# A change to a kernel

A Trainium2 kernel in Tile. Each change is traced through the code before it is run; then its result is given, and at the end why.

## The inputs

From the reference program:

~~~python
D_MODEL = 1024
BATCH = 1
SEQ = 256
DEPTH = 2
N_EVEN = (DEPTH + 1) // 2
N_ODD = DEPTH // 2
EPS = 1e-6
CHUNK = 128
A_WIDTH = D_MODEL // 2
A_GROUPS = 4
A_HD = A_WIDTH // A_GROUPS
B_WIDTH = D_MODEL // 2
POOL_WINDOWS = (2, 4, 8, 16)
B_GROUPS = len(POOL_WINDOWS)
B_HD = B_WIDTH // B_GROUPS
E_IN = 2 * A_WIDTH + B_WIDTH
E_OUT = A_WIDTH + B_WIDTH
C_WIDTH = D_MODEL // 2
CONV_W = 3
MLA_HEADS = 4
Q_LORA = 256
KV_LORA = 256
QK_NOPE = 128
QK_ROPE = 64
QK_HD = QK_NOPE + QK_ROPE
V_HD = 128
ROPE_THETA = 10000.0
Q_BLOCK = 128
O_IN = 3 * C_WIDTH + Q_LORA + KV_LORA + QK_ROPE
O_OUT = C_WIDTH + MLA_HEADS * V_HD
D_FF = 2816
N_EXPERTS = 8
TOP_K = 2
D_FF_EXPERT = 3584
kernel_name = "hybrid_gmlp_pool_conv_mla_moe_adaln"
_drawn_inputs = setup_inputs
def setup_inputs(seed: int = 0) -> dict:
    key = jax.random.key(seed)
    keys = jax.random.split(key, 40)
    ctr = [0]
    def nrm(shape, scale):
        k = keys[ctr[0]]
        ctr[0] += 1
        return jax.random.normal(k, shape, jnp.float32) * scale
    def gain(shape):
        return 1.0 + nrm(shape, 0.1)
    D = D_MODEL
    return {
        "x": nrm((BATCH, SEQ, D), 1.0),
        "c": nrm((BATCH, D), 1.0),
        "positions": jnp.broadcast_to(jnp.arange(SEQ, dtype=jnp.int32), (BATCH, SEQ)),
        "norm_mix_w": gain((DEPTH, D)),
        "norm_ffn_w": gain((DEPTH, D)),
        "ada_w": nrm((DEPTH, D, 6 * D), D ** -0.5),
        "ada_b": nrm((DEPTH, 6 * D), 0.02),
        "e_w_in": nrm((N_EVEN, D, E_IN), D ** -0.5),
        "a_ln_w": gain((N_EVEN, A_WIDTH)),
        "a_ln_b": nrm((N_EVEN, A_WIDTH), 0.02),
        "a_w_s": nrm((N_EVEN, A_GROUPS, CHUNK, CHUNK), CHUNK ** -0.5),
        "a_b_s": gain((N_EVEN, A_GROUPS, CHUNK)),
        "b_w_grp": nrm((N_EVEN, B_GROUPS, B_HD, B_HD), B_HD ** -0.5),
        "b_scale": gain((N_EVEN, B_WIDTH)),
        "e_w_out": nrm((N_EVEN, E_OUT, D), E_OUT ** -0.5),
        "ffn_w_gu": nrm((N_EVEN, D, 2 * D_FF), D ** -0.5),
        "ffn_w_down": nrm((N_EVEN, D_FF, D), D_FF ** -0.5),
        "o_w_in": nrm((N_ODD, D, O_IN), D ** -0.5),
        "c_conv_w": nrm((N_ODD, CONV_W, C_WIDTH), CONV_W ** -0.5),
        "q_a_norm": gain((N_ODD, Q_LORA)),
        "w_uq": nrm((N_ODD, Q_LORA, MLA_HEADS * QK_HD), Q_LORA ** -0.5),
        "kv_norm": gain((N_ODD, KV_LORA)),
        "w_ukv": nrm((N_ODD, KV_LORA, MLA_HEADS * (QK_NOPE + V_HD)), KV_LORA ** -0.5),
        "q_norm_w": gain((N_ODD, QK_HD)),
        "k_norm_w": gain((N_ODD, QK_HD)),
        "o_w_out": nrm((N_ODD, O_OUT, D), O_OUT ** -0.5),
        "router_w": nrm((N_ODD, D, N_EXPERTS), D ** -0.5),
        "moe_w_gu": nrm((N_ODD, N_EXPERTS, D, 2 * D_FF_EXPERT), D ** -0.5),
        "moe_w_down": nrm((N_ODD, N_EXPERTS, D_FF_EXPERT, D), D_FF_EXPERT ** -0.5),
    }
def setup_inputs(seed=0):
    import zlib
    import numpy as np
    out = dict(_drawn_inputs(seed))
    spreads = {}
    factors = {'a_ln_b': 3.388, 'q_a_norm': 3.818, 'q_norm_w': 4.895, 'k_norm_w': 5.889}
    for name, (base, spread) in spreads.items():
        noise = np.random.default_rng([zlib.crc32(name.encode()), seed]).standard_normal(out[name].shape)
        drawn = base * np.exp(spread * noise) if base else spread * noise
        out[name] = __import__('jax').numpy.asarray(drawn.astype(out[name].dtype))
    for name, factor in factors.items():
        out[name] = (out[name] * factor).astype(out[name].dtype)
    return out
~~~

## The kernel

This version passes the check below. Parts that the changes do not touch are left out, as marked.

~~~python
from contextlib import ExitStack
import concourse.bass as bass
import concourse.tile as tile
from concourse import mybir
from concourse._compat import with_exitstack
F32 = mybir.dt.float32
F32R = mybir.dt.float32r
BF16 = mybir.dt.bfloat16
I32 = mybir.dt.int32
U32 = mybir.dt.uint32
AF = mybir.ActivationFunctionType
OP = mybir.AluOpType
AX = mybir.AxisListType
PSUM = bass.MemoryType.PSUM
D = 1024
S = 256
KD = 8
DFF = 2816
NE = 8
EFF = 3584
EPS = 1e-6
CH = 2048
RING = 5
RING2 = 7
HB, LB = 6, 5
NJ = DFF // 128
K_NM, K_NF, K_AB, K_BS, K_CV, K_QA, K_KV = 0, 16, 32, 128, 132, 144, 146
K_QW, K_KW = 148, 149
RANKS = (7, 3, 0, 4, 1, 5, 2, 6)
CAPS = (128, 64, 128, 64, 128, 64, 128, 64)
# ... lines 31 to 34 left out
def trunk_kernel(ctx, tc, x_in, c_in, pos_in, cols_in, rows_in,
                 ws_in, wgrp_in, router_in, ada_in, ein_vp, ein_u, eout, fgu, fdn,
                 oin_q, oin_c, uq_in, ukv_in, oout, mgu, mdn, out):
    nc = tc.nc
    vec, act, pe, gp, sp = nc.vector, nc.scalar, nc.tensor, nc.gpsimd, nc.sync
    per = ctx.enter_context(tc.tile_pool(name="per", bufs=1))
    ring = ctx.enter_context(tc.tile_pool(name="ring", bufs=RING))
    hl = ctx.enter_context(tc.tile_pool(name="hl", bufs=3))
    psA = ctx.enter_context(tc.tile_pool(name="psA", bufs=4, space=PSUM))
    psB = ctx.enter_context(tc.tile_pool(name="psB", bufs=2, space=PSUM))
    psT = ctx.enter_context(tc.tile_pool(name="psT", bufs=2, space=PSUM))
    dense = ctx.enter_context(ExitStack())
    wide = dense.enter_context(tc.tile_pool(name="wide", bufs=1))
    acols = dense.enter_context(tc.tile_pool(name="acols", bufs=1))
    xnp = dense.enter_context(tc.tile_pool(name="xnp", bufs=2))
    adp = dense.enter_context(tc.tile_pool(name="adp", bufs=2))
    class Phase:
        def __init__(self, name, side="left", **bufs):
            self.cm, self.bufs = tc.tile_pool(name=name, bufs=1, side=side, reuse_waits="tile"), bufs
        def __enter__(self):
            self.p = self.cm.__enter__()
            return self
        def __exit__(self, *a):
            return self.cm.__exit__(*a)
        def tile(self, shape, dt, tag=None, name=None):
            return self.p.tile(shape, dt, tag=tag or name, name=name, bufs=self.bufs.get(tag, 2 if tag else 1))
    uid = [0]
    def nm(s):
        uid[0] += 1
        return f"{s}_{uid[0]}"
    rings, loads = [ring], [0]
    def load(src, f):
        loads[0] += 1
        t = rings[loads[0] % len(rings)].tile([128, CH], F32, tag="raw", name=nm("raw"))
        sp.dma_start(t[:, :f], src)
        return t
    def split(src, f):
# ... lines 72 to 88 stand in the diff
            h.copy(q, raw)
        return h
    def low_part(raw, h):
        l = Halves("L", LB, 2 * h.f)
        for q in range(2):
            l.less(q, raw, h)
        return l
    def split_raw(raw, f):
        h = high_part(raw, f)
        return h, low_part(raw, h)
    def psa(n="pa"):
        return psA.tile([128, 512], F32, tag="A", name=nm(n))
    def psb(n="pb"):
        return psB.tile([128, 512], F32, tag="B", name=nm(n))
    def pst(n="pt"):
        return psT.tile([128, 512], F32, tag="T", name=nm(n))
    cact = wide.tile([128, D], F32, tag="w4", name="cact")
    sp.dma_start(cact[0:1, :], c_in)
    cols = wide.tile([128, NCOLS], F32, name="cols")
    sp.dma_start(cols, cols_in)
    xs = []
    for i in range(2):
        t = per.tile([128, D], F32, name=f"x{i}")
        sp.dma_start(t, x_in[i * 128:(i + 1) * 128, :])
        xs.append(t)
    ident = per.tile([128, 128], F32, name="ident")
    iota = per.tile([128, 128], F32, name="iota")
    ones = wide.tile([128, 128], F32, name="ones")
    cmask = wide.tile([128, 256], F32, name="cmask")
    qkrow = wide.tile([128, 160], F32, name="qkrow")
    pos = per.tile([128, 2], I32, name="pos")
    router = wide.tile([128, KD, NE], F32, name="router")
    upper = wide.tile([128, 128], F32, name="upper")
    invf = qkrow[:, 128:160]
    gp.iota(iota, pattern=[[1, 128]], base=0, channel_multiplier=0, allow_small_or_imprecise_dtypes=True)
    dist = wide.tile([128, 128], F32, name="dist")
    gp.iota(dist, pattern=[[1, 128]], base=0, channel_multiplier=-1, allow_small_or_imprecise_dtypes=True)
    vec.tensor_scalar(ident, dist, 0.0, None, op0=OP.is_equal)
    vec.tensor_scalar(upper, dist, 0.0, None, op0=OP.is_ge)
# ... lines 128 to 132 left out
    with Phase("crow") as pool:
        crow = pool.tile([1, D], F32, name="crow")
# ... lines 135 to 137 left out
    def scale_col(layer, part, wcol, q):
        a = acols.tile([128, 2], F32, tag="acol", name=nm("acol"), bufs=8)
        j = part * 8 + q * 2
        vec.scalar_tensor_tensor(a, mods[:, layer, j:j + 2], 1.0, cols[:, wcol + q * 2:wcol + q * 2 + 2], OP.add, OP.mult)
        return a
    def gate_rows(pool, layer, part):
        return gate_copy(pool, [gate_row(layer, part, n, pst()) for n in range(2)])
    def gate_copy(pool, rows):
        g = pool.tile([128, D], F32, tag="w4", name=nm("grow"))
        for n in range(2):
            act.copy(g[:, n * 512:(n + 1) * 512], rows[n])
        return g
    def gate_row(layer, part, n, ps):
        for q in range(4):
            j = part * 8 + n * 4 + q
            pe.transpose(ps[:, q * 128:(q + 1) * 128], mods[:, layer, j:j + 1].to_broadcast([128, 128]), ident)
        return ps
    cosn = wide.tile([128, 2, 2, 32], F32, name="cosn")
# ... lines 156 to 162 left out
        kk = sm.tile([128, 2, 32], F32, name="kk")
# ... lines 164 to 176 left out
    def normed():
        res = []
        for i in range(2):
            ss = sm.tile([128, 4], F32, tag="ss", name=nm("ss"))
            for n in range(2):
                sq = adp.tile([128, 512], BF16, tag="junk", name=nm("sq"))
                act.activation(sq, xs[i][:, n * 512:(n + 1) * 512], AF.Square, scale=1.0 / 32.0, accum_out=ss[:, n:n + 1])
            vec.scalar_tensor_tensor(ss[:, 2:3], ss[:, 0:1], EPS, ss[:, 1:2], OP.add, OP.add)
            gp.tensor_tensor(ss[:, 3:4], ss[:, 2:3], nhalf[:, 0:1], OP.pow)
            xn = xnp.tile([128, D], F32, tag="xn", name=nm("xn"))
            vec.tensor_scalar(xn, xs[i], ss[:, 3:4], None, op0=OP.mult)
            res.append(xn)
        return res
    class HT:
        def __init__(self, pool, xn, layer, ffn, split_it=True):
            self.pool, self.xn, self.layer, self.split = pool, xn, layer, split_it
            self.sc, self.sh = (4, 3) if ffn else (1, 0)
            self.ps, self.out = {}, {}
            self.w = (K_NF if ffn else K_NM) + layer * 8
            if split_it:
                self.H = pool.tile([128, KD, S], F32R, tag="w8", name=nm("hH"))
                self.L = pool.tile([128, KD, S], F32R, tag="w8", name=nm("hL"))
            else:
                self.full = pool.tile([128, KD, S], F32, tag="w8", name=nm("hF"))
        def flip(self, q, tiles=(0, 1), bank=pst):
            if 0 in tiles:
                self.ps[q] = bank()
            ps = self.ps[q]
            for i in tiles:
                for kk in range(2):
                    k = q * 2 + kk
                    pe.transpose(ps[:, kk * 256 + i * 128:kk * 256 + (i + 1) * 128],
                                 self.xn[i][:, k * 128:(k + 1) * 128], ident)
        def evac(self, q, on_act=False, ac=None):
            ac = ac or scale_col(self.layer, self.sc, self.w, q)
            ps = self.ps.pop(q)
            sl = slice(q * 2, q * 2 + 2)
            dst = self.pool.tile([128, 2, S], F32, tag="w2", name=nm("hf")) if self.split else self.full[:, sl, :]
# ... lines 215 to 221 left out
            if self.split:
                act.copy(self.H[:, sl, :], dst)
            self.out[q] = dst
        def low(self, q, eng):
            sl = slice(q * 2, q * 2 + 2)
            eng.tensor_tensor(self.L[:, sl, :], self.out.pop(q), self.H[:, sl, :].bitcast(F32), OP.subtract)
    def mm3_b(outs, ks, xH, xL, wH, wL, first, last, by_tile=False):
        tiles = list(enumerate(outs))
# ... lines 230 to 242 left out
    def wcols(w, k0, kw, bounds):
        return lambda k, n: w[:, (k - k0) * kw + bounds[n][0]:(k - k0) * kw + bounds[n][1]]
# ... lines 245 to 250 left out
    def store_hl(dH, dL, full, eng=vec):
        act.copy(dH, full)
        eng.tensor_tensor(dL, full, dH.bitcast(F32), OP.subtract)
    class Close:
        def __init__(self, pool, outs, parts, g):
            self.pool, self.outs, self.parts, self.g = pool, outs, parts, g
            self.ss = [per.tile([128, 4], F32, tag="ss", name=nm("ss"), bufs=2) for _ in range(2)]
# ... lines 258 to 267 left out
        def add(self, i, n):
            sl = slice(n * 512, (n + 1) * 512)
            t = self.pool.tile([128, 512], F32, tag="w2", name=nm("res"))
# ... lines 271 to 283 left out
        def scaled(self, i, xn):
            for n in range(2):
                sl = slice(n * 512, (n + 1) * 512)
# ... lines 287 to 304 left out
        ps = pst()
        pe.matmul(ps[:, :NE], ones, shs, start=True, stop=True)
        act.copy(shR, ps[:, :NE])
    class Route:
        def __init__(self, lgp, ss):
            self.lgp, self.ss = lgp, ss
            t = lambda n, w, dt=F32: per.tile([128, 2, w], dt, name=n)
            self.stat = per.tile([128, 8, NE], F32, name="stat")
            self.posn, self.mask, self.gates = (self.stat[:, 2 * n:2 * n + 2, :] for n in range(3))
            self.count = self.stat[:, 6, :]
            self.lg, self.l2, self.m1, self.m2 = t("lg", NE), t("l2", NE), t("m1", 8), t("m2", 8)
            self.i1, self.i2, self.f, self.d = t("i1", 8, U32), t("i2", 8, U32), t("f", 2), t("d", 4)
            self.oh1, self.oh2, self.maskb = t("oh1", NE), t("oh2", NE), t("maskb", NE, BF16)
        def top2(self, i, between=None):
# ... lines 319 to 332 left out
        def place(self, i):
            maskb = self.maskb[:, i, :]
            ps = psb("ps")
            pe.matmul(ps[:, 0:8], strict, maskb, start=True, stop=(i == 0))
            if i:
                pe.matmul(ps[:, 0:8], onesb, self.maskb[:, 0, :], start=False, stop=True)
            vec.tensor_copy(self.posn[:, i, :], ps[:, 0:8])
        def rest(self, pool, ranks, caps):
# ... lines 341 to 354 left out
            stat, pl = self.stat, lambda *w: pool.tile([128, *w], F32, name=nm("pl"))
# ... lines 356 to 364 left out
            prod, placed = pool.tile([128, 8, NE, NE], F32, tag="w2", name="prod"), pl(8, NE)
# ... lines 366 to 368 left out
            index = pool.tile([128, NE], I32, name="index")
            vec.tensor_copy(index, placed[:, 7, :])
            above, most = pl(NE), pl(2)
            over = pool.tile([128, 1], I32, name="over")
# ... lines 373 to 412 left out
    place = {key: n for n, key in enumerate(order)}
# ... lines 414 to 428 left out
    def ada(l, p, q):
        half, end = ada_steps(l, p, q)
# ... lines 431 to 433 left out
    def ada_steps(l, p, q):
        raw, _ = raw_of("ada", l, p, q)
        j = p * 8 + q * 2
        def half(a):
            junk = adp.tile([128, D], BF16, tag="junk", name=nm("junk"))
            vec.scalar_tensor_tensor(junk, raw[:, a * D:(a + 1) * D], 1.0, cact, OP.mult, OP.mult,
                                     accum_out=mods[:, l, j + a:j + a + 1])
        return half, lambda: ada_bias(l, j)
    def ada_bias(l, j):
        lo = K_AB + l * 48 + j
        vec.tensor_tensor(mods[:, l, j:j + 2], mods[:, l, j:j + 2], cols[:, lo:lo + 2], OP.add)
    BD = [(0, 512), (512, 1024)]
    with Phase("mix0", w8=5, w4=5, w2=6) as pool:
        sm = pool
# ... lines 448 to 451 left out
        wsT = pool.tile([128, 4, 128], F32, tag="w2", name="wsT")
        wgrp = pool.tile([128, 4, 128], F32, tag="w2", name="wgrp")
# ... lines 454 to 472 left out
        hand = ctx.enter_context(ExitStack())
        hand.enter_context(tc.manual_schedule(engines=MAN | {mybir.EngineType.Pool}))
# ... lines 475 to 479 left out
        for q in range(4):
# ... lines 481 to 485 left out
            w, _ = raw_of("vp", q)
# ... lines 487 to 499 left out
        def gate_u(c):
            w, _ = raw_of("u", c)
# ... lines 502 to 518 left out
        for i in range(2):
            v = vs[i]
            st = sm.tile([128, 6], F32, tag="bn", name=nm("bn"))
# ... lines 522 to 568 left out
        for g2 in range(2):
            sl = slice(g2 * 2, g2 * 2 + 2)
# ... lines 571 to 577 left out
        grow = gate_rows(pool, 0, 2)
# ... lines 579 to 581 left out
        hand.enter_context(tc.manual_schedule(engines=MAN | {mybir.EngineType.Pool}))
        mm3_b(outs, *eo_part(2, we[0]), True, False)
        ada(0, 4, 0)
        r0, _ = raw_of("eo", 0)
# ... lines 586 to 591 left out
        r1, _ = raw_of("eo", 1)
# ... lines 593 to 607 left out
        half, end = ada_steps(0, 3, 2)
        half(0)
        cl0.rstd(0)
        raw = [raw_of(*steps[0])[0]]
        H_ = [Halves("H", HB, CH)]
        L_ = [Halves("L", LB, CH)]
# ... lines 614 to 633 left out
        sm = pool
# ... lines 635 to 649 left out
        ws = {0: (H_[0], L_[0]), 1: split_of(*steps[1])}
        outs = [[psa() for _ in range(2)] for _ in range(2)]
        acts, parts = {}, []
# ... lines 653 to 690 left out
                sg = sm.tile([128, S], F32, tag="sg", name=nm("sg"))
# ... lines 692 to 720 left out
        hand.enter_context(tc.manual_schedule(engines=MAN | {mybir.EngineType.Pool}))
# ... lines 722 to 742 left out
    with Phase("mix1_late", w4=3, w2=2) as late, ExitStack() as early:
        sm = pool = early.enter_context(Phase("mix1", side="right", w8=2, w4=2, w2=7, cg=1, z=1, sq=1, cv=1, cb=1))
# ... lines 745 to 756 left out
            hf[i, half] = full = pool.tile([128, 4, 128], F32, tag="w2", name=nm("hf"))
# ... lines 758 to 765 left out
        def lat_split(i, half, m):
            at = slice(half * 4, half * 4 + 4), slice(i * 128, (i + 1) * 128)
# ... lines 768 to 783 left out
        grows = [gate_row(1, 2, n, psb()) for n in range(2)]
# ... lines 785 to 810 left out
        grow = gate_copy(late, grows)
# ... lines 812 to 814 left out
        cl = [pool.tile([128, 512], F32, tag="w2", name=nm("cl")) for _ in range(2)]
# ... lines 816 to 819 left out
        cqT = [pool.tile([128, 2, S], F32R, tag="w2", name=f"cqT{q}") for q in range(4)]
        for q in range(2):
# ... lines 822 to 826 left out
            full = pool.tile([128, 2, S], F32, tag="w2", name=nm("cf"))
# ... lines 828 to 835 left out
        def conv_mm(c, w):
            wh, wl = w
# ... lines 838 to 880 left out
        vec.tensor_scalar(lmv, lss, EPS, None, op0=OP.add)
# ... lines 882 to 884 left out
        SMS = 192.0 ** -0.5
# ... lines 886 to 933 left out
        mm3_b(ov, (0, 1), toks(cqT[2]), toks(cqT[3]), wcols(w[0], 0, D, BD), wcols(w[1], 0, D, BD), True, True, by_tile=True)
# ... lines 935 to 940 left out
        _, rq = head_rstd(ssn, None, 0, SMS)
# ... lines 942 to 1010 left out
        def scores(h2, i):
# ... lines 1012 to 1020 left out
            sc = sm.tile([128, 2, S], F32, tag="w2", name=nm("sc"))
# ... lines 1022 to 1025 left out
            sums = sm.tile([128, 2], F32, tag="sums", name=nm("sums"))
# ... lines 1027 to 1029 left out
        def weights(i, sv, sums):
            nk = (i + 1) * 128
            vec.reciprocal(sums, sums)
            for hh in range(2):
                vec.tensor_scalar(sv[:, hh], sv[:, hh], sums[:, hh:hh + 1], None, op0=OP.mult)
            pp = pst()
            for hh in range(2):
                for s_ in range(i + 1):
                    pe.transpose(pp[:, hh * nk + s_ * 128:hh * nk + (s_ + 1) * 128], sv[:, hh, s_ * 128:(s_ + 1) * 128], ident)
            prT = sm.tile([128, 512], F32, tag="w2", name=nm("prT"))
            act.copy(prT[:, :2 * nk], pp[:, :2 * nk])
            return prT
# ... lines 1042 to 1077 left out
        sm = pool = late
# ... lines 1079 to 1081 left out
        def flip(i, n):
# ... lines 1083 to 1088 left out
            else:
                if n == 0 or i == 1:
                    xT["wide"] = wide.tile([128, D], F32, tag="w4", name=nm("xT"))
# ... lines 1092 to 1100 left out
        route = Route(lgp, cl_.ss)
        first = [load(mgu[0, 0, c].rearrange("p k n -> p (k n)"), CH) for c in range(3)]
        firstH, firstL = [[Halves(t, b, CH) for n in range(3)] for t, b in (("H", HB), ("L", LB))]
        def high(n, q):
            firstH[n].copy(q, first[n])
        def low(n, q, eng=gp):
            firstL[n].less(q, first[n], firstH[n], eng)
        keep = ctx.enter_context(Phase("keep", side="right", raw=RING2))
# ... lines 1109 to 1111 left out
        xnH, xnL = (keep.tile([128, 2, D], F32R, name=f"xn{n}") for n in "HL")
        def normed_high(i, lo=0, hi=D):
            act.activation(xnH[:, i, lo:hi], xs[i][:, lo:hi], AF.Copy, scale=cl_.ss[i][:, 3:4])
        def normed_low(i, lo=0, hi=D):
            vec.scalar_tensor_tensor(xnL[:, i, lo:hi], xs[i][:, lo:hi], cl_.ss[i][:, 3:4],
                                     xnH[:, i, lo:hi].bitcast(F32), OP.mult, OP.subtract)
        hand = ctx.enter_context(ExitStack())
        hand.enter_context(tc.manual_schedule(engines=MAN | {mybir.EngineType.Pool}))
# ... lines 1120 to 1123 left out
        high(0, 0)
        high(0, 1)
# ... lines 1126 to 1129 left out
        low(0, 0)
        normed_high(0, 0, 512)
        flip(0, 0)
        normed_high(0, 512, D)
        flip(0, 1)
# ... lines 1135 to 1137 left out
        normed_low(0, 0, 512)
        normed_low(0, 512, D)
        high(1, 0)
        flip(1, 0)
        high(1, 1)
        low(0, 1)
# ... lines 1144 to 1146 left out
        flip(1, 1)
        cl_.square(1, 1)
        route.top2(0, lambda: cl_.rstd(1))
        use(1, 0)
        use(1, 1)
        low(1, 0)
        low(1, 1)
        normed_high(1, 0, 512)
        normed_high(1, 512, D)
        high(2, 0)
        high(2, 1)
        low(2, 0)
        early.close()
    dense.close()
    extra = ctx.enter_context(Phase("extra", side="right", raw=1))
    rings.insert(2 + RING2, extra)
    stat = route.stat
    shcol = mods[:, 1, 24:32]
    with Phase("experts", w4=1, w2=2, aTL=1, hgH=1, hgL=1, hgS=1, P=1, PT=3) as pool:
        sm = pool
        iota2 = pool.tile([128, 128], F32, name="iota2")
        ranks, caps = pool.tile([128, NE], F32, name="ranks"), pool.tile([128, 2 * NE], F32, name="caps")
        for half in range(2):
            gp.iota(iota2[:, half * 64:half * 64 + 64], pattern=[[1, 64]], base=0, channel_multiplier=0,
                    allow_small_or_imprecise_dtypes=True)
        for n in range(NE):
            gp.memset(ranks[:, n:n + 1], float(RANKS[n]))
            for s_ in range(2):
                gp.memset(caps[:, s_ * NE + n:s_ * NE + n + 1], float(CAPS[n] + 128 * s_))
        class Gather:
            def __init__(self, slots, cap, step, on_act=False):
                self.slots, self.cap, self.step, self.on_act = slots, cap, step, on_act
                self.P = pool.tile([128, 2, 128], F32R, tag="P", name=nm("P"))
                self.PT = pool.tile([128, S], F32R if cap == 128 else F32, tag="PT", name=nm("PT"))
                if cap == 128:
                    self.H = pool.tile([128, KD, 128], F32R, tag="hgH", name=nm("hgH"))
                    self.L = pool.tile([128, KD, 128], F32R, tag="hgL", name=nm("hgL"))
                else:
                    self.full = pool.tile([128, KD, 64], F32, tag="hgS", name=nm("hgS"))
                self.got = {}
            def rows(self, i):
                vec.tensor_scalar(self.P[:, i, :], iota if self.cap == 128 else iota2,
                                  self.slots[0][i], self.slots[1][i], op0=OP.is_equal, op1=OP.mult)
            def pick(self, n):
                self.got[n] = ps = pst()
                w = self.cap
                for kk in range(self.step):
                    k = n * self.step + kk
                    for m, (src, i) in enumerate(((xnH, 0), (xnH, 1), (xnL, 0), (xnL, 1))):
                        pe.matmul(ps[:, kk * w:(kk + 1) * w], src[:, i, k * 128:(k + 1) * 128], self.P[:, i, :w],
                                  start=(m == 0), stop=(m == 3))
            def part(self, n):
                ps, w = self.got.pop(n), self.cap
                if w == 128:
                    fl = sm.tile([128, self.step, w], F32, tag="w2", name=nm("hgf"))
                for kk in range(self.step):
                    k = n * self.step + kk
                    o = ps[:, kk * w:(kk + 1) * w]
                    to = fl[:, kk, :] if w == 128 else self.full[:, k, :]
                    if self.on_act:
                        act.activation(to, o, AF.Identity, bias=shcol[:, k:k + 1], scale=acolf[:, k:k + 1])
                    else:
                        vec.tensor_scalar(to, o, acolf[:, k:k + 1], shcol[:, k:k + 1], op0=OP.mult, op1=OP.add)
                if w == 128:
                    at = slice(n * self.step, (n + 1) * self.step)
                    store_hl(self.H[:, at, :], self.L[:, at, :], fl)
            def back(self):
                ps = pst()
                for i in range(2):
                    pe.transpose(ps[:, i * 128:(i + 1) * 128], self.P[:, i, :].bitcast(F32), ident)
                act.copy(self.PT, ps[:, :256])
            def all(self):
                self.rows(0)
                self.rows(1)
                for n in range(KD // self.step):
                    self.pick(n)
                    self.part(n)
                self.back()
                return self
        def expert(w, e, j, c):
            if isinstance(e, int):
                return w[e, j, c].rearrange("p k n -> p (k n)")
            return w[bass.ds(e, 1), j, c].rearrange("o p k n -> p (o k n)")
        def up_chunk(gu, c, w, g_):
            mm3_b([gu], (c * 2, c * 2 + 1), lambda k, i: g_.H[:, k, :], lambda k, i: g_.L[:, k, :],
                  wcols(w[0], c * 2, D, BD), wcols(w[1], c * 2, D, BD), c == 0, c == 3)
        def up(e, j, g_):
            gu = psa("g"), psa("u")
            for c in range(4):
                up_chunk(gu, c, split(expert(mgu, e, j, c), CH), g_)
            return gu
        def gated(g, u):
            sg = sm.tile([128, 512], F32, tag="w2", name=nm("msg"))
            act.activation(sg, g, AF.Silu)
            vec.tensor_tensor(sg, sg, u, OP.mult)
            return sg
        def flip(sg):
            ps = pst()
            for q in range(4):
                pe.transpose(ps[:, q * 128:(q + 1) * 128], sg[:, q * 128:(q + 1) * 128], ident)
            aH = pool.tile([128, 4, 128], F32R, tag="aTH", name=nm("aTH"))
            aL = pool.tile([128, 4, 128], F32R, tag="aTL", name=nm("aTL"))
            pv = ps.rearrange("p (q t) -> p q t", q=4)
# ... lines 1250 to 1286 stand in the diff
            vec.tensor_tensor(sg, sg, u, OP.mult)
            return sg
        def flip2(sg):
            ps = pst()
            for q in range(2):
                pe.transpose(ps[:, q * 128:(q + 1) * 128], sg[:, q * 128:(q + 1) * 128], ident)
# ... lines 1293 to 1308 stand in the diff
                    pe.matmul(ps[h], g_.PT[HALF[h], i * 128:(i + 1) * 128], og[HALF[h]], start=True, stop=True)
                for h in range(2):
                    sl = slice(h * 512, (h + 1) * 512)
                    vec.scalar_tensor_tensor(xs[i][:, sl], ps[h], gcol[i], xs[i][:, sl], OP.mult, OP.add)
                    if last:
                        sp.dma_start(out[i * 128:(i + 1) * 128, sl], xs[i][:, sl])
        def slots_of(t, p):
            return [t[:, i, p:p + 1] for i in range(2)], [t[:, 2 + i, p:p + 1] for i in range(2)]
# ... lines 1317 to 1398 stand in the diff
                oh = sm.tile([128, 2 * NE], F32, tag="oh", name="oh")
                vec.tensor_scalar(oh, iota[:, :2 * NE], most[:, 0:1], None, op0=OP.is_equal)
                vec.tensor_scalar(most[:, 0:1], most[:, 0:1], 1.0, None, op0=OP.add)
                pick = sm.tile([128, 16], F32, tag="pick", name="pick")
                jk = sm.tile([128, 2 * NE], F32, tag="jk", name="jk")
                oh2 = oh.rearrange("p (s n) -> p s n", s=2)
                for n in range(8):
                    vec.scalar_tensor_tensor(jk.rearrange("p (s n) -> p s n", s=2),
                                             placed[:, n, None, :].to_broadcast([128, 2, NE]), 1.0, oh2,
                                             OP.mult, OP.mult, accum_out=pick[:, n:n + 1])
                vec.scalar_tensor_tensor(jk, caps, 1.0, oh, OP.mult, OP.mult, accum_out=pick[:, 8:9])
                more = sm.tile([128, 2], I32, tag="more", name="more")
                vec.tensor_tensor(more[:, 0:1], pick[:, 6:7], pick[:, 8:9], OP.is_gt)
                vec.tensor_copy(more[:, 1:2], pick[:, 7:8])
                with tc.If(nc.values_load(more[0:1, 0:1], min_val=0, max_val=1) > 0):
                    e = nc.values_load(more[0:1, 1:2], engines=[mybir.EngineType.SP], min_val=0, max_val=NE - 1)
                    pc = [pick[:, n:n + 1] for n in range(6)]
                    vec.tensor_tensor(pick[:, 0:2], pick[:, 0:2], pick[:, 8:9].to_broadcast([128, 2]), OP.subtract)
# ... lines 1417 to 1424 stand in the diff
    import concourse.bacc as _bacc
    from concourse.bass_utils import run_bass_kernel_spmd as _run
    I = {k: np.asarray(v) for k, v in inputs.items()}
    cc = np.ascontiguousarray
    def colpack(v):
        return v.reshape(-1, 128).T
    cols = np.concatenate([colpack(I["norm_mix_w"]), colpack(I["norm_ffn_w"]), colpack(I["ada_b"]),
                           colpack(I["b_scale"]), colpack(I["c_conv_w"]), colpack(I["q_a_norm"]),
                           colpack(I["kv_norm"]), I["q_norm_w"][:, :128].T, I["k_norm_w"][:, :128].T],
                          axis=1)
    rows = np.concatenate([I["a_ln_w"].ravel(), I["a_ln_b"].ravel(), I["a_b_s"].ravel(),
                           np.concatenate([1.0 / np.minimum(np.arange(1, 129), w) for w in (2, 4, 8, 16)]).astype(np.float32),
                           I["q_norm_w"][0, 128:], I["k_norm_w"][0, 128:],
                           (10000.0 ** (-np.arange(0, 64, 2, dtype=np.float64) / 64)).astype(np.float32)])[None]
    ein = I["e_w_in"][0].reshape(8, 128, 1536)
    vp = ein[:, :, 512:].reshape(4, 2, 128, 1024).transpose(0, 2, 1, 3)
# ... lines 1441 to 1448 left out
    arrays = {
        "x": I["x"][0], "c": I["c"], "pos": I["positions"][0].reshape(2, 128).T,
        "cols": cols, "rows": rows,
        "ws": I["a_w_s"][0].transpose(2, 0, 1), "wgrp": I["b_w_grp"][0].transpose(1, 0, 2),
# ... lines 1453 to 1461 left out
        "mgu": I["moe_w_gu"][0].reshape(8, 4, 2, 128, 2, 7, 512).transpose(0, 5, 1, 3, 2, 4, 6).reshape(8, 7, 4, 128, 2, 1024),
        "mdn": I["moe_w_down"][0].reshape(8, 7, 2, 2, 128, 1024).transpose(0, 1, 2, 4, 3, 5),
# ... lines 1464 to 1466 left out
    for name, a in arrays.items():
        a = cc(a)
        ins[f"in_{name}"] = a
        args.append(nc.dram_tensor(f"in_{name}", a.shape, mybir.dt.from_np(a.dtype), kind="ExternalInput").ap())
    args.append(nc.dram_tensor("out_0", (S, D), F32, kind="ExternalOutput").ap())
# ... lines 1472 to 1474 left out
    return r.results[0]["out_0"].reshape(1, S, D)
~~~

## The check

Each version is built for the chip and then run in the instruction-level simulator with its race detector on. The run must end, and the outputs must be finite and agree with the reference within bounds. A version can fail by a data race, a semaphore race, a deadlock, NaN or inf, wrong values, a read of memory that it has not written, or a refusal by the build. The simulator fills memory that was never written with NaN and refuses most reads of bytes that still belong to an earlier tile. Tile gives a tile its slot at its first write; tiles of one tag take their slots in the order in which the code first writes them, while other ready work may be reordered; a deadlock over slots is found when the kernel is built.

## Change 1, to the kernel above

~~~diff
--- before.py
+++ after.py
@@ -72,17 +72,20 @@
         return split_raw(load(src, f), f)
     class Halves:
         def __init__(self, tag, bufs, f):
-            self.f = f // 2
-            self.t = [hl.tile([128, CH // 2], F32R, tag=tag, name=nm(tag), bufs=bufs) for _ in range(2)]
+            self.f, self.t, self.tag, self.bufs = f // 2, [], tag, bufs
+        def to(self, q):
+            assert q == len(self.t)
+            self.t.append(hl.tile([128, CH // 2], F32R, tag=self.tag, name=nm(self.tag), bufs=self.bufs))
+            return self.half(q)
         def __getitem__(self, at):
             half, lo = divmod(at[1].start, self.f)
             return self.t[half][:, lo:lo + at[1].stop - at[1].start]
         def half(self, q):
             return self.t[q][:, :self.f]
         def copy(self, q, raw):
-            act.copy(self.half(q), raw[:, q * self.f:(q + 1) * self.f])
+            act.copy(self.to(q), raw[:, q * self.f:(q + 1) * self.f])
         def less(self, q, raw, high, eng=vec):
-            eng.tensor_tensor(self.half(q), raw[:, q * self.f:(q + 1) * self.f], high.half(q).bitcast(F32), OP.subtract)
+            eng.tensor_tensor(self.to(q), raw[:, q * self.f:(q + 1) * self.f], high.half(q).bitcast(F32), OP.subtract)
     def high_part(raw, f):
         h = Halves("H", HB, f)
         for q in range(2):
@@ -1250,37 +1253,32 @@
             act.copy(aH, pv)
             vec.tensor_tensor(aL, pv, aH.bitcast(F32), OP.subtract)
             return aH, aL
-        def down(e, j, os_, a, ws={}):
-            for c in range(2):
-                wh, wl = ws[c] if c in ws else split(expert(mdn, e, j, c), CH)
-                mm3_b([os_], (c * 2, c * 2 + 1), lambda k, i: a[0][:, k, :], lambda k, i: a[1][:, k, :],
-                      wcols(wh, c * 2, D, BD), wcols(wl, c * 2, D, BD), j == 0 and c == 0, j == 6 and c == 1)
-        def scatter(gcol, os_, g_):
-            for n in range(2):
-                sl = slice(n * 512, (n + 1) * 512)
-                og = sm.tile([128, 512], F32, tag="w2", name=nm("og"))
-                oH = pool.tile([128, 4, 128], F32R, tag="aTH", name=nm("oH")).rearrange("p q t -> p (q t)")
-                oL = pool.tile([128, 4, 128], F32R, tag="aTL", name=nm("oL")).rearrange("p q t -> p (q t)")
-                vec.tensor_tensor(og, os_[n], grow[:, sl], OP.mult)
-                store_hl(oH, oL, og)
-                for i in range(2):
-                    ps = pst()
-                    pe.matmul(ps, g_.PT[:, i * 128:(i + 1) * 128], oH, start=True, stop=False)
-                    pe.matmul(ps, g_.PT[:, i * 128:(i + 1) * 128], oL, start=False, stop=True)
-                    vec.scalar_tensor_tensor(xs[i][:, sl], ps, gcol[i], xs[i][:, sl], OP.mult, OP.add)
+        def down_chunk(os_, j, c, a, w):
+            mm3_b([os_], (c * 2, c * 2 + 1), lambda k, i: a[0][:, k, :], lambda k, i: a[1][:, k, :],
+                  wcols(w[0], c * 2, D, BD), wcols(w[1], c * 2, D, BD), j == 0 and c == 0, j == 6 and c == 1)
+        def scatter_front(os_, n):
+            og = sm.tile([128, 512], F32, tag="w2", name=nm("og"))
+            oH = pool.tile([128, 4, 128], F32R, tag="aTH", name=nm("oH")).rearrange("p q t -> p (q t)")
+            oL = pool.tile([128, 4, 128], F32R, tag="aTL", name=nm("oL")).rearrange("p q t -> p (q t)")
+            vec.tensor_tensor(og, os_[n], grow[:, n * 512:(n + 1) * 512], OP.mult)
+            store_hl(oH, oL, og)
+            return oH, oL
+        def scatter_back(gcol, g_, n, oH, oL):
+            sl = slice(n * 512, (n + 1) * 512)
+            for i in range(2):
+                ps = pst()
+                pe.matmul(ps, g_.PT[:, i * 128:(i + 1) * 128], oH, start=True, stop=False)
+                pe.matmul(ps, g_.PT[:, i * 128:(i + 1) * 128], oL, start=False, stop=True)
+                vec.scalar_tensor_tensor(xs[i][:, sl], ps, gcol[i], xs[i][:, sl], OP.mult, OP.add)
         HALF = (slice(0, 64), slice(64, 128))
-        def up2(e, j, g_):
-            gu = psa("gu")
-            for c in range(4):
-                w = load(expert(mgu, e, j, c), CH)
-                for kk in range(2):
-                    k = c * 2 + kk
-                    for n in range(2):
-                        for h in range(2):
-                            lo = kk * D + n * 512 + h * 256
-                            pe.matmul(gu[HALF[h], n * 256:(n + 1) * 256], g_.full[:, k, :], w[:, lo:lo + 256],
-                                      start=(k == 0 and n == 0), stop=(k == KD - 1), skip_group_check=True)
-            return gu[:, 0:256], gu[:, 256:512]
+        def up2_chunk(gu, c, w, g_):
+            for kk in range(2):
+                k = c * 2 + kk
+                for n in range(2):
+                    for h in range(2):
+                        lo = kk * D + n * 512 + h * 256
+                        pe.matmul(gu[HALF[h], n * 256:(n + 1) * 256], g_.full[:, k, :], w[:, lo:lo + 256],
+                                  start=(k == 0 and n == 0), stop=(k == KD - 1), skip_group_check=True)
         def gated2(g, u):
             sg = sm.tile([128, 256], F32, tag="w2", name=nm("msg"))
             act.activation(sg, g, AF.Silu)
@@ -1293,16 +1291,16 @@
             a = pool.tile([128, 2, 2, 64], F32, tag="aTH", name=nm("aS"))
             act.copy(a.rearrange("p q h t -> p (q h t)"), ps[:, 0:256])
             return a
-        def down2(e, j, o, a):
-            for c in range(2):
-                w = load(expert(mdn, e, j, c), CH)
-                for kk in range(2):
-                    for h in range(2):
-                        pe.matmul(o[HALF[h]], a[:, kk, c, :], w[:, kk * D + h * 512:kk * D + (h + 1) * 512],
-                                  start=(j == 0 and c == 0 and kk == 0), stop=(j == 6 and c == 1 and kk == 1))
-        def scatter2(gcol, o, g_, last=False):
+        def down2_chunk(o, j, c, a, w):
+            for kk in range(2):
+                for h in range(2):
+                    pe.matmul(o[HALF[h]], a[:, kk, c, :], w[:, kk * D + h * 512:kk * D + (h + 1) * 512],
+                              start=(j == 0 and c == 0 and kk == 0), stop=(j == 6 and c == 1 and kk == 1))
+        def scatter2_front(o):
             og = sm.tile([128, 512], F32, tag="w2", name=nm("og"))
             vec.tensor_tensor(og, o, grow2, OP.mult)
+            return og
+        def scatter2_back(gcol, og, g_, last=False):
             for i in range(2):
                 ps = [(psa if last and i else pst)() for _ in range(2)]
                 for h in range(2):
@@ -1317,82 +1315,152 @@
         def gates_of(t, p):
             return [t[:, 4 + i, p:p + 1] for i in range(2)]
         class Work:
-            def __init__(self, p):
-                self.p, self.wide = p, CAPS[p] == 128
-                self.table = placed if p else stat
+            def __init__(self, p, table):
+                self.p, self.wide, self.table = p, CAPS[p] == 128, table
                 self.e = nc.values_load(index[0:1, p:p + 1], engines=[mybir.EngineType.SP], min_val=0, max_val=NE - 1) if p else 0
+                self.slots, self.gcol = slots_of(table, p), gates_of(table, p)
             def gather(self):
-                self.g = Gather(slots_of(self.table, self.p), CAPS[self.p], 4 if self.wide else 8).all()
-                return self
-            def up(self, j):
-                return (up if self.wide else up2)(self.e, j, self.g)
-            def ahead(self, j):
-                return {0: split(expert(mdn, self.e, j, 0), CH)} if self.wide else {}
-            def down(self, j, a, ws, last=False):
-                if j == 0:
-                    self.os = [psb("o0"), psb("o1")] if self.wide else psa("o")
-                if self.wide:
-                    down(self.e, j, self.os, a, ws)
-                else:
-                    down2(self.e, j, self.os, a)
-                if j == 6:
-                    gcol = gates_of(self.table, self.p)
-                    if self.wide:
-                        scatter(gcol, self.os, self.g)
-                    else:
-                        scatter2(gcol, self.os, self.g, last)
-        blocks = [[(p, j) for p in range(n, NE, 2) for j in range(7)] for n in range(2)]
-        order_ = blocks[0][:2]
-        for n in range(26):
-            order_ += [blocks[1][n], blocks[0][n + 2]]
-        order_ += blocks[1][26:]
-        work, pend = {}, None
-        for p, j in order_:
-            if (p, j) == (0, 0):
-                cur = Gather(slots_of(stat, 0), 128, 2, True)
-                route.place(0)
-                grows = [gate_row(1, 5, n, psa()) for n in range(2)]
-                route.top2(1)
-                cur.rows(0)
-                grow = gate_copy(pool, grows)
-                route.place(1)
-                cur.rows(1)
-                normed_low(1, 0, 512)
-                normed_low(1, 512, D)
-                cur.pick(0)
-                cur.pick(1)
-                cur.part(0)
-                cur.pick(2)
-                cur.part(1)
-                gu = psa("g"), psa("u")
-                cur.pick(3)
-                cur.part(2)
-                up_chunk(gu, 0, (firstH[0], firstL[0]), cur)
-                low(2, 1, vec)
-                cur.part(3)
-                up_chunk(gu, 1, (firstH[1], firstL[1]), cur)
-                up_chunk(gu, 2, (firstH[2], firstL[2]), cur)
-                up_chunk(gu, 3, split(expert(mgu, 0, 0, 3), CH), cur)
-                hand.close()
-                cur.back()
-                grow2 = pool.tile([128, 512], F32, name="grow2")
-                for h in range(2):
-                    act.copy(grow2[HALF[h]], grow[HALF[h], h * 512:(h + 1) * 512])
-                placed, index, most, over = route.rest(pool, ranks, caps)
-                work[0] = Work(0)
-                work[0].g = cur
+                self.g = Gather(self.slots, CAPS[self.p], 2 if self.wide else 8)
+                self.g.rows(0)
+                self.g.rows(1)
+        def chunks(kind, n):
+            p = n // 7 * 2 + (kind[0] == "S")
+            return [(kind, p, n % 7, c) for c in range(4 if kind[1] == "U" else 2)]
+        seq = chunks("LU", 0) + chunks("LU", 1) + chunks("LD", 0) + chunks("SU", 0)
+        for n in range(1, 27):
+            seq += chunks("LD", n) + chunks("LU", n + 1) + chunks("SD", n - 1) + chunks("SU", n)
+        seq += chunks("LD", 27) + chunks("SD", 26) + chunks("SU", 27) + chunks("SD", 27)
+        parted = [ev for ev in seq if ev[0][0] == "L"]
+        AHEAD = 3
+        halves = [(firstH[n], firstL[n]) for n in range(AHEAD)]
+        parted = parted[AHEAD:]
+        work, later = {}, []
+        def at(p):
+            if p not in work:
+                work[p] = Work(p, placed)
+            return work[p]
+        def weights(kind, p, j, c):
+            return expert(mgu if kind[1] == "U" else mdn, at(p).e, j, c)
+        def after(n, f):
+            later.append([n, f])
+        def tick():
+            for item in list(later):
+                item[0] -= 1
+                if item[0] <= 0:
+                    later.remove(item)
+                    item[1]()
+        acts, sums, outs_ = {}, {}, {}
+        lows = []
+        def part_next():
+            if lows:
+                l_, raw, h_ = lows.pop()
+                l_.less(1, raw, h_)
+            if parted:
+                raw = load(weights(*parted.pop(0)), CH)
+                h_, l_ = high_part(raw, CH), Halves("L", LB, CH)
+                l_.less(0, raw, h_)
+                halves.append((h_, l_))
+                lows.append((l_, raw, h_))
+        def run(ev):
+            kind, p, j, c = ev
+            w_ = at(p)
+            if kind == "LU":
+                if c == 0 and p not in sums:
+                    sums[p] = psa("g"), psa("u")
+                up_chunk(sums[p], c, halves.pop(0), w_.g)
+            elif kind == "LD":
+                if (j, c) == (0, 0):
+                    outs_[p] = psb("o0"), psb("o1")
+                down_chunk(outs_[p], j, c, acts[p], halves.pop(0))
+            elif kind == "SU":
+                if c == 0:
+                    sums[p] = psa("gu")
+                up2_chunk(sums[p], c, load(weights(*ev), CH), w_.g)
             else:
-                gu = work[p].up(j)
-            ws = pend[0].ahead(pend[1]) if pend else {}
+                if (j, c) == (0, 0):
+                    outs_[p] = psa("o")
+                down2_chunk(outs_[p], j, c, acts[p], load(weights(*ev), CH))
+            if kind[1] == "U" and c == 3:
+                close_up(kind, p, j)
+            if kind[0] == "L":
+                part_next()
+            if kind[1] == "D" and c == 1 and j == 6:
+                (scatter_steps if w_.wide else scatter2_steps)(w_, outs_.pop(p))
+            tick()
+        def close_up(kind, p, j):
+            wide_ = kind[0] == "L"
+            if wide_:
+                sg = gated(*sums.pop(p))
+            else:
+                gu = sums.pop(p)
+                sg = gated2(gu[:, 0:256], gu[:, 256:512])
+            def turn():
+                acts[p] = (flip if wide_ else flip2)(sg)
+            after(3 if wide_ else 1 if (p, j) == (NE - 1, 6) else 2, turn)
             if j == 6 and p + 2 < NE:
-                work[p + 2] = Work(p + 2).gather()
-            if (p, j) == (0, 1):
-                work[1] = Work(1).gather()
-            sg = (gated if work[p].wide else gated2)(*gu)
-            if pend:
-                pend[0].down(pend[1], pend[2], ws)
-            pend = work[p], j, (flip if work[p].wide else flip2)(sg)
-        pend[0].down(pend[1], pend[2], {}, True)
+                gather_steps(p + 2)
+            if (kind, p, j) == ("LU", 0, 1):
+                gather_steps(1)
+        def gather_steps(p):
+            w_ = at(p)
+            w_.gather()
+            if w_.wide:
+                for n in range(4):
+                    after((1, 1, 4, 5)[n], lambda n=n: w_.g.pick(n))
+                    after((1, 1, 4, 5)[n], lambda n=n: w_.g.part(n))
+                after(6, w_.g.back)
+            else:
+                after(2, lambda: w_.g.pick(0))
+                after(2, lambda: w_.g.part(0))
+                after(4, w_.g.back)
+        def scatter_steps(w_, os_):
+            st = {}
+            def front(n):
+                st[n] = scatter_front(os_, n)
+            front(0)
+            after(2, lambda: scatter_back(w_.gcol, w_.g, 0, *st[0]))
+            after(2, lambda: front(1))
+            after(4, lambda: scatter_back(w_.gcol, w_.g, 1, *st[1]))
+        def scatter2_steps(w_, o):
+            og = scatter2_front(o)
+            if w_.p == NE - 1:
+                scatter2_back(w_.gcol, og, w_.g, True)
+            else:
+                after(2, lambda: scatter2_back(w_.gcol, og, w_.g))
+        cur = Gather(slots_of(stat, 0), 128, 2, True)
+        route.place(0)
+        grows = [gate_row(1, 5, n, psa()) for n in range(2)]
+        route.top2(1)
+        cur.rows(0)
+        grow = gate_copy(pool, grows)
+        route.place(1)
+        cur.rows(1)
+        normed_low(1, 0, 512)
+        normed_low(1, 512, D)
+        cur.pick(0)
+        cur.pick(1)
+        cur.part(0)
+        cur.pick(2)
+        cur.part(1)
+        work[0] = Work(0, stat)
+        work[0].g = cur
+        sums[0] = psa("g"), psa("u")
+        cur.pick(3)
+        cur.part(2)
+        up_chunk(sums[0], 0, halves.pop(0), cur)
+        low(2, 1, vec)
+        cur.part(3)
+        part_next()
+        run(seq[1])
+        placed, index, most, over = route.rest(pool, ranks, caps)
+        cur.back()
+        grow2 = pool.tile([128, 512], F32, name="grow2")
+        for h in range(2):
+            act.copy(grow2[HALF[h]], grow[HALF[h], h * 512:(h + 1) * 512])
+        for ev in seq[2:]:
+            run(ev)
+        assert not later and not halves
+        hand.close()
         rings[:] = [ring]
         with tc.If(nc.values_load(over[0:1, 0:1], min_val=0, max_val=1) > 0):
             with tc.For_i(0, 2 * NE, 1):
@@ -1417,8 +1485,11 @@
                     g_ = Gather((pc[0:2], pc[2:4]), 128, 4).all()
                     os_ = [psb("o0"), psb("o1")]
                     for j in range(7):
-                        down(e, j, os_, flip(gated(*up(e, j, g_))))
-                    scatter(pc[4:6], os_, g_)
+                        a = flip(gated(*up(e, j, g_)))
+                        for c in range(2):
+                            down_chunk(os_, j, c, a, split(expert(mdn, e, j, c), CH))
+                    for n in range(2):
+                        scatter_back(pc[4:6], g_, n, *scatter_front(os_, n))
             finish()
 def kernel(**inputs):
     import numpy as np
~~~

### Trace

1. The hunks, in order.
 - `Halves`: tiles are no longer made in the constructor. `to(q)` makes one per write (tags H, 6 slots, and L, 5 slots), with `assert q == len(self.t)`.
 - `down`, `scatter`, `up2`, `down2`, `scatter2` become per-chunk and front/back pieces (tags w2, aTH, aTL; banks T, A).
 - `Work` and the old loop become `seq`, `run`, `tick`, `after`; `hand.close()` moves behind all experts; later wide gathers use step 2.
 - The fallback loop calls the new pieces.

2. `to` order. `high(0,0)`, `high(0,1)`, `high(1,0)`, `high(1,1)`, `high(2,0)`, `high(2,1)` and `low(0,0)`, `low(0,1)`, `low(1,0)`, `low(1,1)`, `low(2,0)`, then `low(2,1, vec)` are all q=0 before q=1. `high_part` and `low_part` loop 0, 1. The writes of `H_[0]` and `L_[0]` in mix0 are left out.

3. L slots: can 5 slots jam when three chunks need 6 halves? Five are written before the experts. `low(2, 1, vec)` is the sixth and follows `up_chunk(sums[0], 0, halves.pop(0), cur)`, the last reader of the first two. `part_next` then writes the 7th into the other freed slot. In `run(seq[1])`, chunk 1 is consumed first, then `l_.less(1, raw, h_)` and the next `less(0)` take its two. Middle trips repeat this: two freed, two written, five live. Each write waits only on matmuls already issued. H: 6 live, chunk consumed, then two copies. This closes.

4. Counts. Wide events are 28·(4+2) = 168. `parted` drops 3; one `part_next` is by hand and 167 follow in `run`, so the remaining 165 are loaded. `halves` is popped 168 times. The last load leaves a low half in `lows`, finished at the next wide event, two events before its use. `parted[3]` is (LU,0,0,3), the chunk that seq[3] uses. The first call needing `at(p)` for another p comes after `route.rest`, so `placed` and `index` exist; `work[0]` is set by hand with `stat`.

5. First acts. LU0 c3 calls `close_up`; `after(3)` counts that event's own tick, so flip falls at LU1 c1, before LD0. LU1 c3 sets the next flip at LD0 c1, after `down_chunk` has read `acts[0]`, since `tick()` is last in `run`. No activation is overwritten early.

6. Middle trip n: LD n, LU n+1, SD n−1, SU n. Wide flip n+1 comes at SD n−1 c1, after that chunk's matmuls. Small flip n comes at LD n+1 c0. aTH has 2 slots: at the small flip, only wide aH is live beside it; at the wide flip, small a(n−1) has had its last reader issued. aTL has 1: aL(n) ends at LD n c1. No wait points to a later instruction.

7. Scatter of p=0 at LD6 c1. `front(0)` takes oH from aH(6)'s slot while small a(5) keeps the other, and oL takes aL(6)'s slot. At LU7 c0 `scatter_back(..0..)` runs, then `front(1)`; at LU7 c2 the second back. The next aH comes two small events after LU7 c3. `o0`, `o1` in psB are read by then, and LD7 first asks for new ones.

8. w2, 2 slots: does a held `sg` block `hgf` or `og`? At LU6 c3 wide `sg` is live to SD4 c1. `part(0)` and `part(1)` run in the same event, each `fl` being read in `store_hl` before the next; one slot serves both. Small `sg` from SU5 is flipped at LD6 c0 before `og` at LD6 c1. At SD6 c1 (n=7), `og` joins wide `sg` for two in all, then flip releases `sg`, and SU7 c0 releases `og`. `prod` in `rest` precedes any `sg`. Fits.

9. Gathers. Gather(1): rows at LU1 c3, pick and part at LD0 c0, back at SU0 c0; SU0 c0 itself reads `full`, already written at LD0 c0. P (1 slot) was last read by `cur.back()`, issued before. Gather(2): rows at LU6 c3, picks 0 and 1 at that event, 2 at SU5 c0, 3 at c1, back at c2. hgH's old readers, LU6, are issued; LU7 comes after LD6. Gather(3): SU6 c3 rows, pick at LD7 c0, back at LU8 c0, before SU7. P is free each time.

10. PT, 3 slots: p=3 takes p=0's slot at LU8 c0; p=0's last scatter read was at LU7 c2. p=4 takes p=1's after SD6's scatter; p=5 follows the scatter of p=2 at LD13. This pattern repeats to 7.

11. psA, 4 banks: LU holds g and u, SD holds o, SU holds gu; at most 4 live. gu is read by `gated2` at SU c3, so the next LU takes it or others. At p's end, `scatter2_front` reads o at once; the next o comes six trips later. The last `scatter2_back` takes two psA after g, u and gu have been released. psT: each `pst` is evacuated before a third is asked for; `cur.pick(0)`, `cur.pick(1)`, `cur.part(0)` uses exactly 2.

12. Accumulation with step 2: `pick` runs two complete groups, one after the other, in one bank. The Trainium skill (PSUM) says `first_mm` clears bits, not data, so the finished group's values stay. The gu flags are unchanged: start once per 64-partition half, disjoint quadrants.

13. Raw ring: `lows` keeps one raw across at most six small loads before the next wide event reads its second half. `insert(2 + RING2, extra)` needs a list of at least nine, and rings of 5, 7 and 1 give thirteen slots; the list's exact lines (1109 to 1111) are left out. A held span of seven loads is below thirteen.

14. Longer `hand`: route.rest, `values_load` and output DMAs now stand under the manual schedule. In program order each reads values written earlier: `index` in `rest`, `grow` by `gate_copy`, `grow2` before any SD scatter. Whether `manual_schedule` accepts `values_load` on SP rests on the unseen `MAN` and on the builder; no printed line refuses it. `hand.close()` still precedes `tc.If`.

15. Tail: LD27 c1 does front(0); SD26 c0 back(0) and front(1); SU27 c0 back(1). SU27 c3 flips at once through `after(1)`, so SD27 has its `acts[7]`. `later` is empty and `assert not later and not halves` holds. In the last `scatter2_back` the output DMA follows every other scatter of the `seq` events into `xs`, and Tile orders those accesses.

16. Fallback: `scatter_back(pc[4:6], g_, n, *scatter_front(os_, n))` evaluates front first. `split` writes two H and two L and consumes them before the slots recur; aTL is released by the last `down_chunk` before oL. Rebinding `weights` follows the uses of the earlier definition; `Gather.part` has its own `at`.

17. Weighing: no cycle, stale read or lost chunk was found. The riskiest new access is `oH`/`oL` sharing aTH/aTL with the delayed flips; `after(4, lambda: scatter_back(w_.gcol, w_.g, 1, *st[1]))` ending at LU7 c2, before flip 7, closes it. What remains open is the longer manual region over left-out lines. A pass is forecast.

Verdict before the run: it passes the check (chance of passing: 80 in 100).

### Result

The version passed the check. It also gave the right result on a Trainium2 chip.

## Why change 1 passed

A near version deadlocked:

~~~text
DeadlockException: Deadlock detected!
Tile L_853_4679 (needed by I-4681, InstTensorTensor from kernel.py::85) is waiting for a slot of tag 'L' of pool 'hl' (bufs=5); all of that tag's slots are held by L_839_4591, L_840_4592, L_846_4615, L_847_4616, L_852_4678.
Tile H_865_4753 (needed by I-4755, InstTensorCopy from kernel.py::83) is waiting for a slot of tag 'H' of pool 'hl' (bufs=6); all of that tag's slots are held by H_837_4587, H_838_4588, H_844_4611, H_845_4612, H_850_4674, H_851_4675.
Tile raw_906_4904 (needed by I-4905, InstDMACopy from kernel.py::69) is waiting for a slot of tag 'raw' of pool 'extra' (bufs=1); all of that tag's slots are held by raw_849_4672.
[cut]
~~~

From that version to this one (the hunks that bear on the fault; 3 others are left out):

~~~diff
--- before.py
+++ after.py
@@ -1348,4 +1351,15 @@
                     item[1]()
         acts, sums, outs_ = {}, {}, {}
+        lows = []
+        def part_next():
+            if lows:
+                l_, raw, h_ = lows.pop()
+                l_.less(1, raw, h_)
+            if parted:
+                raw = load(weights(*parted.pop(0)), CH)
+                h_, l_ = high_part(raw, CH), Halves("L", LB, CH)
+                l_.less(0, raw, h_)
+                halves.append((h_, l_))
+                lows.append((l_, raw, h_))
         def run(ev):
             kind, p, j, c = ev
@@ -1369,7 +1383,6 @@
             if kind[1] == "U" and c == 3:
                 close_up(kind, p, j)
-            if kind[0] == "L" and parted:
-                nxt = parted.pop(0)
-                halves.append(split(weights(*nxt), CH))
+            if kind[0] == "L":
+                part_next()
             if kind[1] == "D" and c == 1 and j == 6:
                 (scatter_steps if w_.wide else scatter2_steps)(w_, outs_.pop(p))
@@ -1438,5 +1451,5 @@
         low(2, 1, vec)
         cur.part(3)
-        halves.append(split(weights(*parted.pop(0)), CH))
+        part_next()
         run(seq[1])
         placed, index, most, over = route.rest(pool, ranks, caps)
~~~

The L tag has five slots and three chunks in flight have six low halves. `part_next` holds the count at five: after a wide chunk is consumed, `l_.less(1, raw, h_)` finishes the previous chunk and `l_.less(0, raw, h_)` starts the new one. Two slots freed, two taken, each by matmuls already written.

The near version ran `halves.append(split(weights(*nxt), CH))`, writing both low halves at once: two waiting chunks hold four, and a sixth slot is needed. The message shows this: L_853_4679 waits while five are held, two plus two plus L_852_4678.

The numbering places it, likely, after LD0 c1: two names, o0 and o1, fit between L_840 and the next load, and one `pst` between L_847 and raw_849. The four older halves then belong to LD1. The first LD1 chunk needs `acts` from the flip run by `tick()` after that split, and its `vec.tensor_tensor(aL, ...)` is queued behind I-4681 if vector order is kept as written. So LD1 never frees a slot. H_865 and raw_906, held up by raw_849, follow from this. The slot rule comes from the stated Tile behaviour and the message; the flip link is from the code.

The trace in hindsight. The forecast was right. Step 3 decided it: five live low halves, each new one waiting only on earlier matmuls. It did not name the flip that a blocked low half would have held up.

False: step 11, "the next o comes six trips later": SD6 is in trip 7 and SD7, which takes the next `o`, in trip 8, one trip later; the bank is free because `scatter2_front` has read it. Step 13, "needs a list of at least nine": Python's `insert` takes any index.

Steps 2, 13 and 14 leaned on left-out lines (`H_[0]` writes, the ring list, `MAN`). The pass settles that the build accepted `values_load` under the longer manual schedule.

To carry over. When a change prefetches split tiles under a hand-written schedule, count the slots of each tag after every consumption, and check that a write waiting for a slot does not stand, on its engine, ahead of work that the releasing matmul needs.
